# A change to a kernel

A Trainium2 kernel in Tile for eight cores. Each change is traced through the code before it is run; then its result is given, and at the end why.

## The inputs

From the reference program:

~~~python
D_MODEL = 1024
BATCH = 1
SEQ = 256
DEPTH = 2
GRID_W = 64
HEAD_DIM = 64
A_HEADS = 8
A_KV_HEADS = 2
A_GROUPS = A_HEADS // A_KV_HEADS
Q_BLOCK = 128
ROPE_THETA = 10000.0
POOL_WINDOWS = (2, 4, 8, 16)
POOL_GROUP = 128
POOL_WIDTH = POOL_GROUP * len(POOL_WINDOWS)
C_HEADS = 8
NA_ROWS = 8
NA_COLS = 16
A_Q = A_HEADS * HEAD_DIM
A_KV = A_KV_HEADS * HEAD_DIM
C_W = C_HEADS * HEAD_DIM
N_BRANCH = 3
BRANCH_WIDTH = 512
IN_WIDTHS = (A_Q, A_KV, A_KV, POOL_WIDTH, C_W, C_W, C_W, N_BRANCH * D_MODEL)
D_IN = sum(IN_WIDTHS)
D_FF = 2816
CONV_W = 3
EPS = 1e-6
kernel_name = "hybrid_gated_axial_pool_natten_encoder"
_drawn_inputs = setup_float32
def setup_float32(seed: int = 0) -> dict:
    key = jax.random.key(0)
    ks = jax.random.split(key, 20)
    n = lambda k, shape, s: jax.random.normal(k, shape, jnp.float32) * s
    L, D = DEPTH, D_MODEL
    return {
        "x": n(ks[0], (BATCH, SEQ, D), 1.0),
        "norm_mix_pre": 1.0 + n(ks[1], (L, D), 0.1),
        "norm_mix_post": 1.0 + n(ks[2], (L, D), 0.1),
        "norm_ffn_pre": 1.0 + n(ks[3], (L, D), 0.1),
        "norm_ffn_post": 1.0 + n(ks[4], (L, D), 0.1),
        "w_in": n(ks[5], (L, D, D_IN), D ** -0.5),
        "b_gate": n(ks[6], (L, N_BRANCH * D), 0.1),
        "qk_norm_q": 1.0 + n(ks[7], (L, HEAD_DIM), 0.1),
        "qk_norm_k": 1.0 + n(ks[8], (L, HEAD_DIM), 0.1),
        "w_pool": n(ks[9], (L, len(POOL_WINDOWS), POOL_GROUP, POOL_GROUP), POOL_GROUP ** -0.5),
        "pool_scale": 1.0 + n(ks[10], (L, POOL_WIDTH), 0.1),
        "rpb": n(ks[11], (L, C_HEADS, 2 * NA_ROWS - 1, 2 * NA_COLS - 1), 0.5),
        "w_branch": n(ks[12], (L, N_BRANCH, BRANCH_WIDTH, D), BRANCH_WIDTH ** -0.5),
        "w_out": n(ks[13], (L, D, D), D ** -0.5),
        "w_up": n(ks[14], (L, D, 2 * D_FF), D ** -0.5),
        "conv_w": n(ks[15], (L, CONV_W, 2 * D_FF), CONV_W ** -0.5),
        "conv_b": n(ks[16], (L, 2 * D_FF), 0.01),
        "w_down": n(ks[17], (L, D_FF, D), D_FF ** -0.5),
    }
def setup_float32(seed=0):
    import zlib
    import numpy as np
    out = dict(_drawn_inputs(seed))
    spreads = {}
    factors = {'qk_norm_q': 4.442, 'qk_norm_k': 4.386, 'conv_b': 4.959}
    for name, (base, spread) in spreads.items():
        noise = np.random.default_rng([zlib.crc32(name.encode()), seed]).standard_normal(out[name].shape)
        drawn = base * np.exp(spread * noise) if base else spread * noise
        out[name] = __import__('jax').numpy.asarray(drawn.astype(out[name].dtype))
    for name, factor in factors.items():
        out[name] = (out[name] * factor).astype(out[name].dtype)
    return out
def setup_inputs():
    return {k: jnp.asarray(v).astype(jnp.bfloat16) for k, v in setup_float32(0).items()}
~~~

## The kernel

This version passes the check below. Parts that the changes do not touch are left out, as marked.

~~~python
import numpy as np
import ml_dtypes
from concourse import mybir
import concourse.bass as bass
A = mybir.ActivationFunctionType
O = mybir.AluOpType
AX = mybir.AxisListType
BF = mybir.dt.bfloat16
F32 = mybir.dt.float32
ALL = ("core_a", "core_b", "hbm")
GROUPS = [list(range(8))]
EPS = 1e-6
# ... lines 13 to 24 left out
def _const_tables():
    cols = []
    pos = 0
    def add(name, arr):
# ... lines 29 to 33 left out
        cols.append(full)
    p = np.arange(128)
    add("ident", np.eye(128))
# ... lines 37 to 39 left out
    add("flip", flip)
    swp = np.zeros((128, 128))
    swp[p ^ 16, p] = 1
    add("swp", swp)
# ... lines 44 to 48 left out
    add("selp", sel)
    selr = np.zeros((128, 128))
    selr[rows % 16 < 4] = 1.0 / 1024
    add("selr", selr)
# ... lines 53 to 55 left out
    add("selc", selc)
# ... lines 57 to 60 left out
    add("m01", ok.astype(np.float32))
    add("mneg", np.where(ok, 0.0, NEG))
# ... lines 63 to 68 left out
    hi = np.arange(4).astype(np.float32)[None] * freq[:, None]
    lo = np.arange(64).astype(np.float32)[None] * freq[:, None]
    bh, bl = (b == 0)[:, None], (b == 1)[:, None]
    rope = np.concatenate(
        [
            np.where(bh, np.cos(hi), 0.0) * sc,
            np.where(bl, np.cos(lo), 0.0) * sc,
            np.where(bh, np.sin(hi), 0.0) * sg * sc,
            np.where(bl, np.sin(lo), 0.0) * sg * sc,
# ... lines 78 to 82 left out
    for r in range(8):
        w = (2, 4, 8, 16)[r // 2]
        tt = (r % 2) * 128 + np.arange(128)
        lo = np.clip(tt - w // 2, 0, 256)
        hi = np.clip(tt + w - w // 2, 0, 256)
        M = ((s[:, None] >= lo) & (s[:, None] < hi)) / (hi - lo)[None] - (s[:, None] == tt[None])
        mg[r] = M.reshape(2, 128, 128).transpose(1, 0, 2)
    return cb, rope, mg.astype(ml_dtypes.bfloat16)
def kernel(tc, ins, outs):
    nc = tc.nc
    out = outs[0]
    V, S, G, T = nc.vector, nc.scalar, nc.gpsimd, nc.tensor
# ... lines 95 to 101 left out
    with ExitStack() as es:
# ... lines 103 to 120 left out
        def ld(out, in_, depth=3):
# ... lines 122 to 127 left out
            big.append(d)
            return d
        ss_r = []
        for l in range(L):
            ss_r.append(sb.tile([128, 256], BF, name=f"ss_r{l}"))
# ... lines 133 to 138 left out
        fx_r = sb.tile([128, 8, 256], BF, name="fx_r")
        fs_r = sb.tile([128, 256], BF, name="fs_r")
        fo_r = [sb.tile([128, 8, 65], F32, name=f"fo_r{t}") for t in range(2)]
# ... lines 142 to 152 left out
        def ldq(out, in_):
            loadq.append(lambda: ld(out, in_))
# ... lines 155 to 159 left out
        def new_win(l):
            win.append(sb.tile([128, 8, 896], BF, name=f"win{l}", tag="win"))
# ... lines 162 to 193 left out
        def load_wup(l):
            wup.append([sb.tile([128, 8, 352], BF, name=f"wup{l}{h}", tag=f"wup{h}") for h in range(2)])
# ... lines 196 to 204 left out
        def load_wdn(l):
            wdp.append(sb.tile([128, 8, 256], BF, name=f"wdp{l}", tag="wdp"))
            wdt.append(sb.tile([96, 8, 128], BF, name=f"wdt{l}", tag="wdt"))
# ... lines 208 to 229 left out
        gfb = sb.tile([128, 128], BF, name="gfb")
# ... lines 231 to 240 left out
        G.dma_start(out=vra[0:16], in_=ins["norm_mix_pre"].rearrange("l (k c) -> (l k) c", k=8))
        for vi, nm in enumerate(("qk_norm_q", "qk_norm_k")):
            G.dma_start(out=vra[16:18, 64 * vi : 64 * vi + 64], in_=ins[nm][:, :])
        vrp = sb.tile([8, 128], BF, name="vrp")
        G.dma_start(out=vrb[0:16], in_=ins["norm_ffn_pre"].rearrange("l (k c) -> (l k) c", k=8))
        G.dma_start(out=vrb[16:18], in_=ins["norm_mix_post"][:, :])
        G.dma_start(out=vrb[18:20], in_=ins["norm_ffn_post"][:, :])
        G.dma_start(out=vrp[:], in_=ins["pool_scale"].rearrange("l (g c) -> (l g) c", g=4))
        def load_small():
            q = G
# ... lines 251 to 268 left out
        def pump(n, after=None):
            for i in range(n):
                f = loadq.pop(0)
                if i == 0 and after is not None:
                    gate[0] = after
                f()
        new_win(0)
        load_win(0, 0, 2)
        pump(2)
# ... lines 278 to 280 left out
        pump(2)
        load_braw(0, nc.sync)
        load_win(0, 4, 7)
        pump(4)
# ... lines 285 to 288 left out
        pump(len(loadq))
# ... lines 290 to 292 left out
        def fill(n):
            p = ps()
            for i in range(n):
                T.matmul(p[:], zz[:, 0:128], zz[:], start=True, stop=True)
        fill(5)
# ... lines 298 to 310 left out
        xb = sb.tile([128, 8, 256], BF, name="xb")
        x32 = sb.tile([128, 8, 256], F32, name="x32")
        xg = sb.tile([128, 8, 256], BF, name="xg")
        xf = sb.tile([128, 8, 256], BF, name="xf")
        rmg = sb.tile([128, 8, 256], BF, name="rmg", tag="rmg")
# ... lines 316 to 328 left out
        def T32(nm, **k):
            return tmp.tile([128, 256], F32, name=nm, **k)
        def gpre(l, k):
            return va[:, 8 * l + k : 8 * l + k + 1]
        def gffn(l, k):
            return vb[:, 8 * l + k : 8 * l + k + 1]
        def hold(i):
            return pp.tile([128, 512], F32, name=f"hold{i}", tag=f"hold{i}", bufs=1)
        def rope_tables(l, e):
# ... lines 338 to 340 left out
            for i in range(2):
                o = 68 * i
                e.tensor_tensor(
# ... lines 344 to 346 left out
                    O.add,
                )
        biasm = [sb.tile([128, 2, 256], BF, name=f"biasm{l}") for l in range(L)]
        def make_bias(l, e):
            for t in range(2):
# ... lines 352 to 355 left out
                e.tensor_tensor(
                    v3(biasm[l]), v3(biasm[l]), C("mneg").unsqueeze(1).broadcast_to([128, 4, 64]), O.add
# ... lines 358 to 363 left out
        def make_diag(l, e, a, b):
            if a == 0:
                dg.append(sb.tile([128, 18, 128], BF, name=f"dg{l}", tag="dg"))
# ... lines 367 to 372 left out
        def fuse_pool(l):
# ... lines 374 to 383 left out
            def finish():
# ... lines 385 to 387 left out
                S.copy(wfp[l][:].rearrange("p a b -> p (a b)"), pf[:])
            return finish
        def rstd_col():
            c = tmp.tile([128, 2], F32, name="rcol", bufs=2)
            S.activation(c[:], msc[:], A.Ln, bias=epsc[:])
            S.activation(c[:], c[:], A.Exp, scale=-0.5)
            return c
        def diag(out, c, e):
            for t in range(2):
                if e is S:
                    S.activation(out[:, t], ident, A.Copy, scale=c[:, t : t + 1])
# ... lines 399 to 408 left out
        def ecol(e):
            ec = tmp.tile([128, 2], F32, name="ec")
            V.tensor_scalar(ec[:], msc[:], EPS, EPS * EPS, O.mult, O.add)
            return diag(tmp.tile([128, 2, 128], BF, name="ed"), ec, e)
        sscr = tmp.tile([128, 1024], BF, name="sscr", tag="ot0")
        whl = sb.tile([128, 2, 8, 128], BF, name="whl", tag="rmg")
        for t in range(2):
            S.activation(sscr[:], xn[:, t], A.Square, accum_out=msc[:, t : t + 1])
        pts = [ps(BF), ps(BF)]
        def xtr(t, ks):
            for k in ks:
# ... lines 420 to 424 left out
        xtr(0, range(8))
        ptv = ps(BF)
        T.transpose(ptv[:, 0:32], vra[:, :], C("ident", 0, 32)[:, 0:32])
        xtr(1, range(8))
        fill(2)
        V.tensor_copy(va[:], ptv[:, 0:32])
        for h in range(4):
            V.tensor_copy(
                xb[:, 2 * h : 2 * h + 2].rearrange("p a b -> p (a b)"),
                pts[h // 2][:, 512 * (h % 2) : 512 * (h % 2) + 512],
            )
        def whi(k, e):
            if e is V:
                V.tensor_scalar(whl[:, 0, k], win[0][:, k, 0:128], gpre(0, k), None, O.mult)
            else:
                S.activation(whl[:, 0, k], win[0][:, k, 0:128], A.Copy, scale=gpre(0, k))
        for k in range(8):
            whi(k, S)
        for k in range(8):
            V.scalar_tensor_tensor(
                whl[:, 1, k], win[0][:, k, 0:128], gpre(0, k), whl[:, 0, k], O.mult, O.subtract
            )
        V.tensor_scalar(msc[:], msc[:], 1.0 / 1024, None, O.mult)
        ed0 = ecol(V)
        S.copy(swp32[:], C("swp"))
        for k in (0, 1, 2, 3):
            S.activation(xg[:, k], xb[:, k], A.Copy, scale=gpre(0, k))
        G.tensor_scalar(xg[:, 6], xb[:, 6], gpre(0, 6), None, O.mult)
        def rope0():
            gsp = ps()
            T.matmul(gsp[:, 0:2], swp32[:], va[:, 16:18], start=True, stop=True)
            return gsp
        def late_vectors():
            vps2 = ps(BF)
            T.transpose(vps2[:, 0:32], vrb[:, :], C("ident", 0, 32)[:, 0:32])
            T.transpose(vps2[:, 32:40], vrp[:, :], C("ident", 0, 8)[:, 0:8])
            for j in range(3):
                src = cv[:, j : 256 : 2] if j < 2 else cv[:, 256:352]
                n = 128 if j < 2 else 96
                T.transpose(vps2[0:n, 40 + 16 * j : 56 + 16 * j], src, C("ident", 0, 16)[:, 0:16])
            for t in range(2):
                T.transpose(vps2[:, 128 + 128 * t : 256 + 128 * t], xno[:, t], ident)
            return vps2
        def late_vectors1(vps2):
            S.copy(lvs[:, 0:72], vps2[:, 0:72])
            S.copy(lvs[0:96, 72:88], vps2[0:96, 72:88])
            S.copy(xown[:], vps2[:, 128:384])
        def late_vectors2(e):
            e.tensor_scalar(hb[:], vb[:, 20:26], 0.5, None, O.mult)
            e.tensor_scalar(hpm[:], vb[:, 16:18], 0.5, None, O.mult)
            e.tensor_tensor(gsq[:], vb[:, 16:20], vb[:, 16:20], O.mult)
            e.tensor_tensor(gfm[:], hpm[:], vb[:, 26:28], O.mult)
            e.tensor_tensor(gfg[:], vb[:, 18:19], vb[:, 28:29], O.mult)
            o = CB["selp"][0]
            for i, c in enumerate((0, 1, 2)):
                e.tensor_scalar(selw[:, i], cb[:, o + 16 : o + 32], gsq[:, c : c + 1], None, O.mult)
                e.tensor_tensor(selw[:, i], selw[:, i], cb[:, o : o + 16], O.add)
        selx = lambda: cb[:, CB["selp"][0] + 32 : CB["selp"][0] + 48]
        es.enter_context(nc.allow_low_precision("bf16")) if hasattr(nc, "allow_low_precision") else None
        allbufs = ys_r[:1] + yp_r[:1] + mg_r[:1] + ss_r + ac_r[0] + [mx_r, fg_r, fx_r, fs_r] + fo_r
        cc = es.enter_context(
            tc.collective(replica_groups=GROUPS, shared_outs=[b[:] for b in allbufs], sems=25)
        )
        sems = list(cc.sems)
        def bcast(dst, src, pattern="R p f -> S p R f"):
            sem = sems.pop(0)
            inc = cc.remote_dma_broadcast_einops(dst, src, remote_sem=sem, repeat=pattern)
# ... lines 492 to 498 stand in the diff
            sq = tmp.tile([128, 256], BF, name="sqmix")
            S.activation(sq[:], p[:, 0:256], A.Square, scale=scale_sq)
            p2 = ps()
            T.matmul(p2[0:16, 0:256], selx(), xm[:], start=True, stop=False)
            T.matmul(p2[0:16, 0:256], sel, sq[:], start=False, stop=True)
            pss = tmp.tile([16, 256], BF, name="pss")
            last = S.copy(pss[:], p2[0:16, 0:256])
            pay = tmp.tile([128, 256], BF, name="pay", bufs=2)
            V.tensor_scalar(pay[:], p[:, 0:256], gcol, None, O.mult)
            bcast(ssdst[:], pss[:], "R p f -> S (R p) f")
            bcast(xdst[:], pay[:])
            return pay, last
        def stats(ssr, e, mid=None):
            pr, prc = ps(), ps()
            for t in range(2):
                T.matmul(
                    prc[:, 3 * t : 3 + 3 * t], ssr[:, t * 128 : t * 128 + 128], C("selc"), start=True, stop=True
                )
            T.matmul(pr[:, 0:256], C("selr"), ssr[:], start=True, stop=True)
            pc = prc[:, 0:6].rearrange("p (t i) -> p t i", t=2)
            rc = tmp.tile([128, 2], F32, name="rc", bufs=2)
            S.activation(rc[:], pc[:, :, 0], A.Ln, bias=epsc[:])
            lr = T32("lr")
            S.activation(lr[:], pr[:, 0:256], A.Ln, bias=epsc[:])
            S.activation(rc[:], rc[:], A.Exp, scale=-0.5)
            a = tmp.tile([128, 2], F32, name="cha")
            V.tensor_tensor(a[:], pc[:, :, 1], rc[:], O.mult)
            V.tensor_tensor(a[:], a[:], pc[:, :, 2], O.add)
            e.tensor_tensor(a[:], a[:], rc[:], O.mult)
            e.tensor_tensor(msc[:], msc[:], a[:], O.add)
            r = T32("r")
            S.activation(r[:], lr[:], A.Exp, scale=-0.5)
            if mid is not None:
                mid()
            return r, rc, rstd_col()
        def xup(k, mix, r, old, new, e, t=None):
            if t is None:
                t = T32("xt0" if e is V else "xt1", bufs=2)
                e.tensor_tensor(t[:], mix[:, k], r[:], O.mult)
            e.tensor_tensor(new[:, k], old[:, k], t[:], O.add)
        def own_up(pay, r):
            t = T32("xt0", bufs=2)
            V.tensor_tensor(t[:], pay[:], r[:], O.mult)
            V.tensor_tensor(xown[:], xown[:], t[:], O.add)
        xa = {}
        RORD = list(range(8))
        for l in range(L):
            w = win[l]
            def wq(k, a, b):
                return w[:, k, a:b]
            t1s, sqa, u, sw, ff = T32("t1s"), tmp.tile([128, 256], BF, name="sqa"), T32("u"), T32("sw"), T32("ff")
            vu = tmp.tile([128, 2, 256], BF, name="vu")
            qc = tmp.tile([64, 256], BF, name="qc")
            kc = tmp.tile([64, 256], BF, name="kc")
            qa = tmp.tile([64, 256], F32, name="qa")
            ka = tmp.tile([64, 256], F32, name="ka")
            gps = [None] * 3
            vps = hold(2 if l == 0 else 0)
            def vmm(src, vp_, t):
                for k in range(8):
                    T.matmul(
                        vp_[:, t * 256 : t * 256 + 256],
                        src[:, k, t * 128 : t * 128 + 128],
                        wq(k, 256, 512),
                        start=(k == 0),
                        stop=(k == 7),
                    )
            def vev(t):
                if l == 0:
                    S.activation(vu[:, t], vps[:, t * 256 : t * 256 + 256], A.Copy, scale=rxc[:, t : t + 1])
                else:
                    S.activation(vbs[:, t], vps[:, t * 256 : t * 256 + 256], A.Copy, scale=rcx[:, t : t + 1])
                    S.activation(vu[:, t], vap[:, t * 256 : t * 256 + 256], A.Copy, scale=rxc[:, t : t + 1])
            def vadd(t):
                G.tensor_tensor(vu[:, t], vu[:, t], vbs[:, t], O.add)
            def gmm(n, ks):
                if gps[n] is None:
                    gps[n] = hold(n)
                for k in ks:
                    T.matmul(
                        gps[n][:, 0:256],
                        wq(k, 512 + 128 * n, 640 + 128 * n),
                        xg[:, k],
                        start=(k == 0),
                        stop=(k == 7),
                    )
            def gsl(ks):
                for k in ks:
                    gmm(0, [k])
                    gmm(1, [k])
            t2p = hold(1)
            if l == 0:
                t1 = ps()
                for i in range(2):
                    for k in range(8):
                        T.matmul(
                            t1[:, 0:256], whl[:, i, k], xb[:, k], start=(i == 0 and k == 0), stop=(i == 1 and k == 7)
                        )
                    if i == 0:
                        gsp = rope0()
                ed = ed0
                V.tensor_copy(gsw[:], gsp[:, 0:2])
                rope_tables(0, V)
                S.copy(t1s[:], t1[:, 0:256])
                S.activation(sqa[:], t1[:, 0:256], A.Square)
                rxc = rstd_col()
                d32 = col_diag(rxc, G)
                make_bias(0, G)
            else:
                tb = ps()
                r, rc, rxc = stats(fs_r, G)
                for k in range(8):
                    T.matmul(tb[:, 0:256], wq(k, 0, 128), fg_r[:, k], start=(k == 0), stop=(k == 7))
                vmm(fg_r, vps, 0)
                vbs = tmp.tile([128, 2, 256], BF, name="vbs")
                rcx = tmp.tile([128, 2], F32, name="rcx")
                V.tensor_tensor(t1s[:], tb[:, 0:256], r[:], O.mult)
                V.tensor_tensor(t1s[:], t1s[:], xa["t1"][:], O.add)
                S.activation(sqa[:], t1s[:], A.Square)
                for k in range(7):
                    G.tensor_tensor(rmg[:, k], fg_r[:, k], r[:], O.mult)
                ed = ecol(V)
                V.tensor_tensor(rcx[:], rc[:], rxc[:], O.mult)
                d32 = col_diag(rxc, S)
            swp, fps = ps(), ps()
            T.matmul(swp[:, 0:256], swp32[:], t1s[:], start=True, stop=True)
            T.matmul(fps[:, 0:256], blk64[:], sqa[:], start=True, stop=False)
            for t in range(2):
                T.matmul(fps[:, t * 128 : t * 128 + 128], one[:], ed[:, t], start=False, stop=(t == 1))
            S.activation(ff[:], fps[:, 0:256], A.Ln)
            S.activation(ff[:], ff[:], A.Exp, scale=-0.5)
            V.tensor_tensor(u[:], t1s[:], ropet[l][:, 0:256], O.mult)
            if l == 0:
                for k in (4, 5):
                    V.tensor_scalar(xg[:, k], xb[:, k], gpre(0, k), None, O.mult)
                lv = late_vectors()
            V.tensor_tensor(sw[:], swp[:, 0:256], ropet[l][:, 256:512], O.mult)
            V.tensor_tensor(u[:], u[:], sw[:], O.add)
            if l == 0:
                V.tensor_scalar(xg[:, 7], xb[:, 7], gpre(0, 7), None, O.mult)
            rxp = rowb(d32)
            rx = T32("rx")
            S.copy(rx[:], rxp[:, 0:256])
            for k in range(8):
                T.matmul(
                    t2p[:, 0:256], wq(k, 128, 256), (xg if l == 0 else fg_r)[:, k], start=(k == 0), stop=(k == 7)
                )
            V.tensor_tensor(qa[:], u[0:64], ff[0:64], O.mult)
            V.tensor_tensor(ka[:], u[64:128], ff[64:128], O.mult)
            if l == 1:
# ... lines 649 to 656 stand in the diff
                for k in range(2):
                    G.tensor_scalar(xf[:, k], xb[:, k], gffn(0, k), None, O.mult)
            nms = [tmp.tile([128, 2], F32, name=f"nm{br}") for br in range(2)]
            Ps = [tmp.tile([128, 2, 256], BF, name=f"P{br}") for br in range(2)]
            sms = [tmp.tile([128, 2], F32, name=f"sm{br}") for br in range(2)]
            rss = [tmp.tile([128, 2], F32, name=f"rs{br}") for br in range(2)]
            Ds = [tmp.tile([128, 2, 128], BF, name=f"D{br}") for br in range(2)]
            PTs = [tmp.tile([128, 2, 256], BF, name=f"PT{br}") for br in range(2)]
            sps, pts2 = [None, None], [None, None]
            def smax(br, t):
                V.tensor_reduce(nms[br][:, t : t + 1], sps[br][t][:, 0:256], AX.X, O.max, negate=True)
            def expo(br, t):
                S.activation(
                    Ps[br][:, t],
                    sps[br][t][:, 0:256],
                    A.Exp,
                    bias=nms[br][:, t : t + 1],
                    accum_out=sms[br][:, t : t + 1],
                )
            def dmat(br, t):
                V.reciprocal(rss[br][:, t : t + 1], sms[br][:, t : t + 1])
                V.tensor_scalar(Ds[br][:, t], ident, rss[br][:, t : t + 1], None, O.mult)
            def ptmm(br, t):
                if t == 0:
                    pts2[br] = [ps(), ps()]
                for kt in range(2):
                    T.matmul(
                        pts2[br][t][:, kt * 128 : kt * 128 + 128],
                        Ps[br][:, t, kt * 128 : kt * 128 + 128],
                        Ds[br][:, t],
                        start=True,
                        stop=True,
                    )
            def ptcp(br, t):
                o = PTs[br][:, :, t * 128 : t * 128 + 128]
                i = pts2[br][t][:, 0:256].rearrange("p (a b) -> p a b", a=2)
                if t:
                    S.copy(o, i)
                else:
                    V.tensor_copy(o, i)
            def pvmm(br, yp):
                lo = 64 - 64 * br
                for kt in range(2):
                    T.matmul(
                        yp[lo : lo + 64, 256:512], vu[:, kt, lo : lo + 64], PTs[br][:, kt], start=(kt == 0), stop=(kt == 1)
                    )
            K8, KA, KB = range(8), range(4), range(4, 8)
            ypay = tmp.tile([128, 256], BF, name="ypay")
            dpay = tmp.tile([128, 128], BF, name="dpay")
            th = tmp.tile([128, 3, 256], BF, name="th")
            sps[1] = [ps(), ps()]
            for t in range(2):
                T.matmul(sps[1][t][:, 0:256], qa[:, t * 128 : t * 128 + 128], ka[:], start=True, stop=True)
            if l == 1:
                vmm(fg_r, vps, 1)
                t2s = T32("t2s")
                V.tensor_tensor(t2s[:], t2p[:, 0:256], r[:], O.mult)
                V.tensor_tensor(t2s[:], t2s[:], xa["t2"][:], O.add)
            else:
                t2s = t2p
                vmm(xg, vps, 0)
            smax(1, 0)
            expo(1, 0)
            smax(1, 1)
            expo(1, 1)
            V.scalar_tensor_tensor(qc[:], t2s[0:64, 0:256], 0.125, rx[0:64, 0:256], O.mult, O.mult)
            V.tensor_tensor(kc[:], t2s[64:128, 0:256], rx[64:128, 0:256], O.mult)
            sps[0] = [ps(), ps()]
            for t in range(2):
                o = sps[0][t][:, 0:256]
# ... lines 727 to 736 stand in the diff
                vmm(xg, vps, 1)
            else:
                fill(1)
            smax(0, 0)
            expo(0, 0)
            dmat(1, 1)
            ptmm(1, 1)
            smax(0, 1)
            expo(0, 1)
            if l == 0:
# ... lines 747 to 798 stand in the diff
                for k in range(4, 8):
                    V.tensor_scalar(xf[:, k], xb[:, k], gffn(0, k), None, O.mult)
            za, zb, zc = ps(), ps(), ps()
            for g in range(4):
                T.matmul(
                    zb[:, 0:256].rearrange("p (a t) -> p a t", a=2),
                    wfp[l][:, g],
                    yp_r[l][:, 2 * g : 2 * g + 2],
                    start=(g == 0),
                    stop=(g == 3),
                )
            for rr in range(8):
# ... lines 811 to 829 stand in the diff
                    wk = (
                        wup[l][h][:, k, j:256:2] if j < 2 else wup[l][h][:, k, 256:352]
                    )
                    T.matmul(
                        bank[0:n, (1 - h) * 256 : (1 - h) * 256 + 256],
                        wk,
                        src[:, k],
                        start=((split or h == 1) and k == KORD[0]),
                        stop=((split or h == 0) and k == KORD[-1]),
                    )
            def upa(j, h, ks=KORD):
                if len(ups) == j:
                    ups.append(hold(j))
                upmm(ups[j], j, h, xf, False, ks)
            def uev(j):
                n = 128 if j < 2 else 96
                ua = tmp.tile([128, 2, 256], BF, name=f"ua{j}")
# ... lines 847 to 858 stand in the diff
                upa(1, 1)
# ... lines 860 to 874 stand in the diff
                load_win(1, 0, 7)
                load_win(1, 7, 10)
                load_branch(1)
                load_wo(1)
                pump(11, e3)
                load_braw(1, nc.sync)
                nc.sync.dma_start(out=gfb[:], in_=ins["norm_ffn_post"][1:2, :].broadcast_to([128, 128]))
# ... lines 882 to 892 stand in the diff
                upmm(ubk[j, h], j, h, fg_r, True)
            ubs, cps = {}, {}
            tts = {}
            def ubev(j, h):
                n = 128 if j < 2 else 96
                s = 1 - h
                tt = tmp.tile([128, 256], BF, name="tt", bufs=4)
                V.tensor_tensor(tt[0:n], ubk[j, h][0:n, s * 256 : s * 256 + 256], r[0:n], O.mult)
                V.tensor_tensor(tt[0:n], tt[0:n], uas[j][0:n, s], O.add)
                tts[j, h] = tt
            def ubfin(j, h):
                n = 128 if j < 2 else 96
                s = 1 - h
                V.tensor_tensor(ubt[j % 2][0:n, s, 1:257], tts[j, h][0:n], rfb[0:n], O.mult)
                ubs[j] = ubt[j % 2]
            def conv(j, h):
                n = 128 if j < 2 else 96
                cp = ps()
                for wi in range(3):
                    T.matmul(
                        cp[0:n, 0:256],
                        dg[l][0:n, (h * 3 + j) * 3 + wi, 0:n],
                        ubs[j][0:n, 1 - h, wi : wi + 256],
                        start=(wi == 0),
                        stop=(wi == 2),
                    )
                cps[j, h] = cp
            def gact(j):
                n = 128 if j < 2 else 96
                ge = tmp.tile([128, 256], BF, name="ge", bufs=2)
                S.activation(ge[0:n], cps[j, 1][0:n, 0:256], A.Gelu_apprx_tanh, bias=ccol(l, 1, j, 3))
                act = tmp.tile([128, 256], BF, name="act", bufs=2)
                ai = V.scalar_tensor_tensor(act[0:n], cps[j, 0][0:n, 0:256], ccol(l, 0, j, 3), ge[0:n], O.add, O.mult)
                bcast(ac_r[l][j][:], act[0:n])
                return ai
            def xs(ks, e):
                for k in ks:
                    xup(k, mx_r, r, old, new, e)
            def xgc(ks):
                if l == 0:
                    for k in ks:
                        S.activation(xg[:, k], x32[:, k], A.Copy, scale=gpre(1, k))
            upb(0, 1)
# ... lines 936 to 941 stand in the diff
            S.copy(rfb[:], rfp[:, 0:256])
            S.preload_act_table_set(GEL)
            ubev(0, 0)
            xs((7, 6, 5, 4), G)
            ubfin(0, 1)
            ubfin(0, 0)
            ubev(1, 1)
            upb(1, 0)
            conv(0, 1)
            conv(0, 0)
            ubfin(1, 1)
# ... lines 953 to 959 stand in the diff
            conv(1, 0)
            xs((3, 2), G)
            xgc((7, 6))
            upb(2, 1)
            ubev(2, 1)
            ubfin(2, 1)
            upb(2, 0)
# ... lines 967 to 978 stand in the diff
            if l == 0:
                own_up(pay, r)
                w1 = win[1]
                fp = ps()
                def dmm(j):
                    for rr in range(8):
                        T.matmul(
                            fp[:, 0:256],
                            wdn(j, rr),
                            ac_r[l][j][:, rr],
                            start=(j == 0 and rr == 0),
                            stop=(j == 2 and rr == 7),
# ... lines 991 to 1008 stand in the diff
                    for k in range(8):
                        T.matmul(
                            vap[:, t * 256 : t * 256 + 256],
                            xg[:, k, t * 128 : t * 128 + 128],
                            w1[:, k, 256:512],
                            start=(k == 0),
                            stop=(k == 7),
                        )
                make_bias(1, V)
            else:
# ... lines 1019 to 1025 stand in the diff
                                fp[t][:, 0:128],
                                ac_r[l][j][:, rr, t * 128 : t * 128 + 128],
                                wdn(j, rr),
# ... lines 1029 to 1040 stand in the diff
                    for k in range(8):
                        T.transpose(pt[:, k * 128 : k * 128 + 128], xb[:, k, t * 128 : t * 128 + 128], ident)
                    if t:
# ... lines 1044 to 1060 stand in the diff
~~~

## The check

Each version is built for the chip and then run in the instruction-level simulator with its race detector on. The run must end, and the outputs must be finite and agree with the reference within bounds. A version can fail by a data race, a semaphore race, a deadlock, NaN or inf, wrong values, a read of memory that it has not written, or a refusal by the build. The simulator fills memory that was never written with NaN and refuses most reads of bytes that still belong to an earlier tile. Tile gives a tile its slot at its first write; tiles of one tag take their slots in the order in which the code first writes them, while other ready work may be reordered; a deadlock over slots is found when the kernel is built.

## Change 1, to the kernel above

~~~diff
--- before.py
+++ after.py
@@ -492,7 +492,7 @@
             cc.wait_inc(sem, inc, acquire=[dst])
         def send_post(p, scale_sq, gcol, g2, sel, ssdst, xdst):
             payg = tmp.tile([128, 256], BF, name="payg")
-            V.tensor_scalar(payg[:], p[:, 0:256], g2, None, O.mult)
+            S.activation(payg[:], p[:, 0:256], A.Copy, scale=g2)
             bcast(fg_r[:], payg[:])
             xm = tmp.tile([128, 256], BF, name="xm")
             V.scalar_tensor_tensor(xm[:], p[:, 0:256], gcol, xown[:], O.mult, O.mult)
@@ -649,8 +649,12 @@
                 vev(0)
                 vadd(0)
                 G.tensor_tensor(rmg[:, 7], fg_r[:, 7], r[:], O.mult)
-                for k in range(4):
-                    G.tensor_tensor(xg[:, k], xg[:, k], rmg[:, k], O.add)
+                def xgadd(ks):
+                    for k in ks:
+                        G.tensor_tensor(xg[:, k], xg[:, k], rmg[:, k], O.add)
+                xgadd((0, 1))
+                vadd(1)
+                xgadd((2, 3))
             else:
                 late_vectors1(lv)
                 late_vectors2(G)
@@ -727,10 +731,6 @@
                 T.matmul(o, C("flip"), biasm[l][:, t], start=True, stop=False)
                 T.matmul(o, qc[:, t * 128 : t * 128 + 128], kc[:], start=False, stop=True)
             vev(0 if l == 0 else 1)
-            if l == 1:
-                vadd(1)
-                for k in range(4, 8):
-                    G.tensor_tensor(xg[:, k], xg[:, k], rmg[:, k], O.add)
             dmat(1, 0)
             ptmm(1, 0)
             if l == 0:
@@ -747,52 +747,56 @@
                 vev(1)
             ptcp(1, 0)
             ptcp(1, 1)
+            dmat(0, 0)
+            ptmm(0, 0)
+            dmat(0, 1)
+            ptmm(0, 1)
+            ptcp(0, 0)
             ypd = ps()
             for t in range(2):
                 T.matmul(ypd[:, 0:128], vu[:, t, 128:256], mgt[:, t], start=(t == 0), stop=(t == 1))
-            dmat(0, 0)
-            ptmm(0, 0)
             V.tensor_copy(dpay[:], ypd[:, 0:128])
             bcast(yp_r[l][:], dpay[:])
-            dmat(0, 1)
-            ptmm(0, 1)
             pvmm(1, ypd)
-            fill(1)
-            ptcp(0, 0)
+            gmm(0, KA)
             ptcp(0, 1)
             S.copy(ypay[0:64], ypd[0:64, 256:512])
             bcast(ys_r[l][0:64], ypay[0:64])
             pvmm(0, ypd)
             e1 = V.tensor_copy(ypay[64:128], ypd[64:128, 256:512])
             bcast(ys_r[l][64:128], ypay[64:128])
-            pump(4, e1)
+            pump(4 if l == 0 else 6, e1)
             S.preload_act_table_set(GEL)
             def gfin(n):
                 gt = T32("gt", bufs=2)
                 V.tensor_tensor(gt[:], gps[n][:, 0:256], rx[:], O.mult)
                 S.activation(th[:, n], gt[:], A.Tanh, bias=hb[:, 3 * l + n : 3 * l + n + 1], scale=0.5)
+            if l == 1:
+                for q in (2, 3):
+                    V.tensor_tensor(
+                        xg[:, 2 * q : 2 * q + 2], xg[:, 2 * q : 2 * q + 2], rmg[:, 2 * q : 2 * q + 2], O.add
+                    )
             fuse2 = fuse_pool(l)
             if l == 0:
-                for k in range(4, 8):
-                    V.tensor_scalar(xf[:, k], xb[:, k], gffn(0, k), None, O.mult)
                 for k in (2, 3):
                     G.tensor_scalar(xf[:, k], xb[:, k], gffn(0, k), None, O.mult)
                 rope_tables(1, G)
             else:
                 for k in (7, 6, 5, 4, 3):
                     xup(k, fx_r, r, x32, x32, G)
-                xup(0, fx_r, r, x32, x32, V)
-            gmm(1, K8)
+            gmm(1, KA)
+            gmm(0, KB)
+            gfin(0)
+            gmm(1, KB)
+            fuse2()
             gfin(1)
-            gmm(0, K8)
-            fuse2()
-            gfin(0)
             gmm(2, K8)
             if l == 1:
-                xup(1, fx_r, r, x32, x32, V)
+                xup(0, fx_r, r, x32, x32, V)
             gfin(2)
             if l == 1:
-                for k in (7, 6, 0, 5):
+                xup(1, fx_r, r, x32, x32, V)
+                for k in (7, 6, 5, 0, 4, 1, 3):
                     S.activation(xf[:, k], x32[:, k], A.Copy, scale=gffn(1, k))
             S.preload_act_table_set(NLE)
             if l == 0:
@@ -811,19 +815,21 @@
                 T.matmul(za[:, 0:256], wbac[l][0:64, rr], ys_r[l][0:64, rr], start=(rr == 0), stop=(rr == 7))
             for rr in range(8):
                 T.matmul(zc[:, 0:256], wbac[l][64:128, rr], ys_r[l][64:128, rr], start=(rr == 0), stop=(rr == 7))
-            ms = []
-            for n, z in ((1, zb), (0, za), (2, zc)):
-                m = T32(f"m{n}")
-                V.scalar_tensor_tensor(m[:], th[:, n], 1.0, z[:, 0:256], O.add, O.mult)
-                ms.append(m)
-                if n == 0:
-                    V.tensor_tensor(ms[0][:], ms[0][:], ms[1][:], O.add)
+            ms = [T32(f"m{n}") for n in range(3)]
+            zs = (za, zb, zc)
+            def mz(n):
+                V.scalar_tensor_tensor(ms[n][:], th[:, n], 1.0, zs[n][:, 0:256], O.add, O.mult)
+            mz(1)
+            mz(0)
+            mz(2)
+            V.tensor_tensor(ms[0][:], ms[0][:], ms[1][:], O.add)
             mpay = tmp.tile([128, 256], BF, name="mpay")
             e2 = V.tensor_tensor(mpay[:], ms[0][:], ms[2][:], O.add)
             bcast(mg_r[l][:], mpay[:])
-            pump(2, e2)
+            if l == 0:
+                pump(2, e2)
             ups, uas, ubk = [], [], {}
-            KORD = (7, 6, 0, 5, 1, 4, 3, 2)
+            KORD = (7, 6, 5, 0, 4, 1, 3, 2)
             def upmm(bank, j, h, src, split=False, ks=KORD):
                 n = 128 if j < 2 else 96
                 for k in ks:
@@ -847,12 +853,14 @@
                 S.copy(ua[0:n].rearrange("p a b -> p (a b)"), ups[j][0:n])
                 uas.append(ua)
             if l == 0:
+                for k in range(4, 8):
+                    V.tensor_scalar(xf[:, k], xb[:, k], gffn(0, k), None, O.mult)
                 make_diag(0, V, 0, 9)
                 make_diag(0, G, 9, 18)
             else:
                 xup(2, fx_r, r, x32, x32, V)
                 own_up(pay, r)
-                for k in (1, 4, 3, 2):
+                for k in (2,):
                     S.activation(xf[:, k], x32[:, k], A.Copy, scale=gffn(1, k))
             if l == 0:
                 upa(0, 1)
@@ -860,15 +868,17 @@
                 upa(2, 1)
             else:
                 for j in range(3):
-                    upa(j, 1, KORD[:4])
+                    upa(j, 1, KORD[:5])
+                for j in range(2):
+                    upa(j, 1, KORD[5:])
             mp = ps()
             for rr in range(8):
                 T.matmul(mp[:, 0:256], wo[l][:, rr], mg_r[l][:, rr], start=(rr == 0), stop=(rr == 7))
             if l == 0:
                 fill(3)
             else:
-                for j in range(2):
-                    upa(j, 1, KORD[4:])
+                upa(2, 1, KORD[5:])
+                upa(0, 0, KORD[:5])
             pay, e3 = send_post(mp, 0.5, hpm[:, l : l + 1], gfm[:, l : l + 1], selw[:, l], ss_r[l], mx_r)
             if l == 0:
                 new_win(1)
@@ -882,11 +892,11 @@
             else:
                 pump(3, e3)
                 make_diag(1, V, 0, 18)
-                upa(2, 1, KORD[4:])
-            upa(0, 0)
+            upa(0, 0, KORD if l == 0 else KORD[5:])
             uev(0)
-            upa(1, 0)
-            r, rc, rfc = stats(ss_r[l], V, lambda: uev(1))
+            if l == 1:
+                upa(1, 0)
+            r, rc, rfc = stats(ss_r[l], V, (lambda: uev(1)) if l == 1 else None)
             old, new = (xb, x32) if l == 0 else (x32, xb)
             def upb(j, h):
                 ubk[j, h] = ps() if h else hold(j)
@@ -936,6 +946,9 @@
             upb(0, 0)
             d32 = col_diag(rfc, V)
             ubev(0, 1)
+            if l == 0:
+                upa(1, 0)
+                uev(1)
             upb(1, 1)
             rfp = rowb(d32)
             rfb = tmp.tile([128, 256], BF, name="rfb")
@@ -953,7 +966,7 @@
             ubev(1, 0)
             ubfin(1, 0)
             gact(0)
-            xs((0,), V)
+            xs((0, 1), V)
             upa(2, 0)
             uev(2)
             conv(1, 1)
@@ -967,12 +980,11 @@
             ubev(2, 0)
             ubfin(2, 0)
             gact(1)
-            xgc((5, 0))
+            xgc((5, 0, 4, 1, 3))
             conv(2, 1)
             conv(2, 0)
-            xs((1,), V)
             e4 = gact(2)
-            xgc((4, 3, 2, 1))
+            xgc((2,))
             S.preload_act_table_set(NLE)
             def wdn(j, rr):
                 return wdp[l][:, rr, 128 * j : 128 * j + 128] if j < 2 else wdt[l][:, rr]
@@ -991,18 +1003,21 @@
                         )
                 def apart(nm, c):
                     p = ps()
-                    for k in (7, 6, 5, 0, 4, 3, 2, 1):
-                        T.matmul(p[:, 0:256], w1[:, k, c : c + 128], xg[:, k], start=(k == 7), stop=(k == 1))
+                    for k in KORD:
+                        T.matmul(
+                            p[:, 0:256], w1[:, k, c : c + 128], xg[:, k], start=(k == KORD[0]), stop=(k == KORD[-1])
+                        )
                     xa[nm] = T32("xa" + nm)
-                    S.copy(xa[nm][:], p[:, 0:256])
+                    return lambda: S.copy(xa[nm][:], p[:, 0:256])
                 dmm(0)
-                apart("t1", 0)
+                apart("t1", 0)()
                 dmm(1)
                 dmm(2)
                 load_wup(1)
                 load_wdn(1)
-                apart("t2", 128)
+                t2cp = apart("t2", 128)
                 pay, e5 = send_post(fp, 1.0, vb[:, 18:19], gfg[:], selw[:, 2], fs_r, fx_r)
+                t2cp()
                 pump(10, e5)
                 vap = hold(2)
                 for t in range(2):
@@ -1019,7 +1034,7 @@
                 fp = [ps(), ps()]
                 payo = [tmp.tile([128, 65], F32, name=f"payo{t}") for t in range(2)]
                 scr = tmp.tile([128, 128], F32, name="scr")
-                for j in range(3):
+                def dmt(j):
                     for t in range(2):
                         for rr in range(8):
                             T.matmul(
@@ -1029,12 +1044,7 @@
                                 start=(j == 0 and rr == 0),
                                 stop=(j == 2 and rr == 7),
                             )
-                    if j < 2:
-                        fill(2)
-                for t in range(2):
-                    V.tensor_tensor(payo[t][:, 0:64].bitcast(BF), fp[t][:, 0:128], gfb[:], O.mult)
-                    S.activation(scr[:], fp[t][:, 0:128], A.Square, accum_out=payo[t][:, 64:65])
-                    bcast(fo_r[t][:], payo[t][:])
+                dmt(0)
                 x1n = sb.tile([128, 2, 1024], BF, name="x1n", tag="xn")
                 for t in range(2):
                     pt = ps(BF)
@@ -1044,17 +1054,42 @@
                         S.copy(x1n[:, t], pt[:])
                     else:
                         V.tensor_copy(x1n[:, t], pt[:])
+                dmt(1)
+                dmt(2)
+                for t in range(2):
+                    S.activation(scr[:], fp[t][:, 0:128], A.Square, accum_out=payo[t][:, 64:65])
+                    V.tensor_tensor(payo[t][:, 0:64].bitcast(BF), fp[t][:, 0:128], gfb[:], O.mult)
+                    bcast(fo_r[t][:], payo[t][:])
                 ots = [tmp.tile([128, 8, 128], BF, name=f"ot{t}", tag=f"ot{t}") for t in range(2)]
-                for t in range(2):
+                fo = [fo_r[t][:].bitcast(BF) for t in range(2)]
+                x1v = [x1n[:, t].rearrange("p (r c) -> p r c", r=8) for t in range(2)]
+                rns = []
+                def osum(t):
                     ssn = tmp.tile([128, 1], F32, name="ssn", bufs=2)
                     V.tensor_reduce(ssn[:], fo_r[t][:, :, 64], AX.X, O.add)
                     rn = tmp.tile([128, 1], F32, name="rnn", bufs=2)
                     S.activation(rn[:], ssn[:], A.Ln, bias=epsc[:], scale=1.0 / 1024)
                     S.activation(rn[:], rn[:], A.Exp, scale=-0.5)
-                    fo = fo_r[t][:].bitcast(BF)
-                    x1v = x1n[:, t].rearrange("p (r c) -> p r c", r=8)
-                    lo, hi = slice(0, 4), slice(4, 8)
-                    S.activation(ots[t][:, hi], fo[:, hi, 0:128], A.Copy, scale=rn[:])
-                    V.scalar_tensor_tensor(ots[t][:, lo], fo[:, lo, 0:128], rn[:], x1v[:, lo], O.mult, O.add)
-                    V.tensor_tensor(ots[t][:, hi], ots[t][:, hi], x1v[:, hi], O.add)
-                    nc.sync.dma_start(out=out[0, 128 * t : 128 * t + 128], in_=ots[t][:])
+                    rns.append(rn)
+                def oact(t, sl):
+                    S.activation(ots[t][:, sl], fo[t][:, sl, 0:128], A.Copy, scale=rns[t][:])
+                def ofma(t, sl):
+                    V.scalar_tensor_tensor(
+                        ots[t][:, sl], fo[t][:, sl, 0:128], rns[t][:], x1v[t][:, sl], O.mult, O.add
+                    )
+                def oadd(t, sl):
+                    V.tensor_tensor(ots[t][:, sl], ots[t][:, sl], x1v[t][:, sl], O.add)
+                def ost(t, sl, a, b):
+                    nc.sync.dma_start(out=out[0, 128 * t : 128 * t + 128, 128 * a : 128 * b], in_=ots[t][:, sl])
+                lo, hi = slice(0, 4), slice(4, 8)
+                osum(0)
+                ofma(0, lo)
+                osum(1)
+                oact(0, hi)
+                oadd(0, hi)
+                ost(0, slice(0, 8), 0, 8)
+                ofma(1, lo)
+                ost(1, lo, 0, 4)
+                oact(1, hi)
+                oadd(1, hi)
+                ost(1, hi, 4, 8)
~~~

### Trace

1. The hunks, in order.
- `send_post`: `payg` moves from V to S (reads PSUM `p`, scale `g2`).
- Line 649, l=1: the `xg[0..3]` adds become `xgadd`, and `vadd(1)` is inserted between them (`vu`, `vbs`).
- Line 727: the old l=1 block `vadd(1)` plus G adds of `xg[4..7]` is deleted.
- Line 747: `dmat/ptmm(0,*)` go ahead of `ypd`; `gmm(0, KA)` replaces a `fill(1)`; pump 4 becomes 6 for l=1; V adds `xg[4..7]` in pairs; gate matmuls are split in KA/KB; the `xf` orders change.
- Line 811: `ms`/`mz` restated; `pump(2, e2)` only for l=0; `KORD` reordered.
- Lines 847 to 892: `xf[4..7]` for l=0 placed later; `upa` calls split; `upa(1,0)` and `uev(1)` moved for l=0.
- Lines 936 to 967: l=0 `upa(1,0)`, `uev(1)` after `ubev(0,1)`; `xs((0, 1), V)`; `xgc` regrouped.
- Line 991: `apart` returns its copy as a lambda; the `t2` copy follows `send_post`.
- Lines 1019 to 1060: `dmt(j)`, transposes between, output split into helpers and three stores.

2. `S.activation(payg[:], p[:, 0:256], A.Copy, scale=g2)`. Is it legal? ScalarE reads PSUM and writes bf16 to SBUF, and the Trainium skill's ScalarE page gives scale as a per-partition pointer operand. `g2` is a [128,1] column of `gfm` or `gfg`, written in `late_vectors2` at l=0. Closed.

3. The l=1 block after hunk two runs: `vev(0)`, `vadd(0)`, `rmg[:, 7]`, `xgadd((0, 1))`, `vadd(1)`, `xgadd((2, 3))`. What does `vadd(1)` read? `G.tensor_tensor(vu[:, t], vu[:, t], vbs[:, t], O.add)` with t=1 reads `vu[:, 1]` and `vbs[:, 1]`. The only printed writer of `vbs[:, 1]` is `vev(1)`: `S.activation(vbs[:, t], vps[...], A.Copy, scale=rcx...)`, which also writes `vu[:, 1]` from `vap`.

4. Where is `vev(1)` at l=1? The sole call is `vev(0 if l == 0 else 1)`, which stands after the `sps[0]` score matmuls, far below line 649. The other printed `vev(1)` follows `vmm(xg, vps, 1)` and lies in an l=0 branch. Its source is later too: `vmm(fg_r, vps, 1)` is issued under `if l == 1:` after the `sps[1]` matmuls. The hunk covers the old lines 649 to 656 whole, starting `vev(0)`, so no unseen line hides between `if l == 1:` and the `else`.

5. Could an earlier iteration have filled those bytes? At l=1 `vu = tmp.tile(...)` is a new tile; its half 0 is written by `vev(0)`, so it has its slot, and half 1 has no write. If the slot is that of l=0's `vu`, half 1 still holds that tile's bytes. `vbs = tmp.tile([128, 2, 256], BF, name="vbs")` is created only at l=1, so there half 1 has never been written under that name. Only half 0 has been, by `vev(0)`.

6. Could the scheduler move `vadd(1)` behind `vev(1)`? Dependencies follow the written order: `vadd(1)` comes first, so `vev(1)` is a later writer of `vu[:, 1]` and `vbs[:, 1]` and must wait for the read (write after read). The order is therefore fixed the wrong way round on every schedule. Even if the read were let through, `vev(1)` would afterwards overwrite `vu[:, 1]` with the `vap` part alone, and the `vbs` part would never be added, because hunk three removed the later `vadd(1)`. The values for `pvmm` would then be wrong as well.

7. Slots, since a deadlock would be met at build. Three banks go to `hold0..2`, so at most five remain for `ps()`; its real `bufs` is in a left-out line. First writes run `sps[1]` two, `sps[0]` two, `pts2[1]` two, `pts2[0]` two, `ypd`. With five slots the first `pts2[0]` bank takes the second `sps[1]` bank, freed by `expo(1, 1)`; the second takes `sps[0][0]`, freed by `expo(0, 0)`; `ypd` takes `sps[0][1]`, freed by `expo(0, 1)`. All these readers stand earlier. No cycle there.

8. `gmm(0, KA)` opens `hold(0)` earlier. At l=1 `vps` is also `hold(0)`, last read by `vev(1)`, which precedes it. `gmm(1, KA)` takes `hold(1)`, last used by `t2p`, whose readers (`t2s`, or `qc`/`kc` at l=0) precede. Groups 0 and 1 interleave, but sit in different banks, so each start clears only its own bank. Closed.

9. `xg[4..7]` at l=1: V adds `rmg[4..7]` in pairs before `gmm(1, KA)` and before `gmm(0, KB)`, the first reader of k=4. `gmm(0, KA)` reads k=0..3, which `xgadd` has written. Closed.

10. `xf` at l=1: (7,6,5,0,4,1,3) come after `xup(0)`, `xup(1)` and the G updates of 7..3; k=2 follows `xup(2)`. `upa(j, 1, KORD[:5])` reads 7,6,5,0,4; the rest 1,3,2. Bank j starts only with h=1 and stops with h=0 at the last k; `upa(0, 0, KORD[:5])` follows the complete `upa(0, 1)`. Pumps at l=1 total 6+3=9 against 4+2+3=9. Closed.

11. l=0: `uev(1)` comes before `ubev(1, 1)`, which reads `uas[1]`, and before `upb(1, 0)`, which takes `hold(1)`. `uas` is still appended in order 0,1,2. `xs((0, 1), V)` precedes the `xgc` that reads x32[1]. Closed.

12. The tail: `dmt(0)` to `dmt(2)` keep start at j=0 and stop at j=2 in two separate banks; the transposes write other `ps(BF)` banks. `rns[0]` and `rns[1]` sit in a two-slot tag. The three stores cover columns 0 to 1024 for t=0, then 0 to 512 and 512 to 1024 for t=1, each after its writes. Closed.

13. One fault stands: at l=1 `vadd(1)` reads halves of `vu` and `vbs` that the current tiles have not written. It is certain on every schedule and is met before its later effect, the missing `vbs` term. Unwritten memory is NaN in the simulator, so a NaN report is the nearest alternative. The forecast is a refused read of unwritten or stale tile bytes.

Verdict before the run: it reads memory that it has not written, or goes out of bounds (chance of passing: 3 in 100).

### Result

The version read memory that it had not written, or went out of bounds.

~~~text
concourse.bass_interp.WorkerFailure: Worker process crashed during simulation: 1 (exit code 1), 2 (exit code 1), 4 (exit code 1), 5 (exit code 1), 6 (exit code 1), 7 (exit code 1), 8 (exit code 1)
Worker 1 raised RuntimeError: Attempt to read data for sbuf tensor vu_1024 (id: 171) accessed memory that's potentially conflicting with
- vu_308 (line 550, id: 84)
(The other workers' errors are in this exception's `raised`, and on stderr.)
~~~

## Trying a fix

Steps 3 to 6 found this fault. In the message `vu_1024` is the second layer's `vu`, read by the early `vadd(1)`; `vu_308` (line 550) is likely the first layer's, whose bytes half 1 still holds. `vadd(1)` has to follow the `vev(1)` that writes both operands.

~~~diff
--- before.py
+++ after.py
@@ -654,5 +654,4 @@
                         G.tensor_tensor(xg[:, k], xg[:, k], rmg[:, k], O.add)
                 xgadd((0, 1))
-                vadd(1)
                 xgadd((2, 3))
             else:
@@ -732,4 +731,6 @@
                 T.matmul(o, qc[:, t * 128 : t * 128 + 128], kc[:], start=False, stop=True)
             vev(0 if l == 0 else 1)
+            if l == 1:
+                vadd(1)
             dmat(1, 0)
             ptmm(1, 0)
~~~

`vev(1)` now writes half 1 of `vu` and `vbs` before `vadd(1)` reads them, and the sum is complete before the `ypd` matmuls and `pvmm` read `vu`. No tile or bank is added, and `xgadd` and the paired additions on V stay. What could remain is a fault in the tail or in the bank order that the early stop hid; steps 7 to 12 found none. Chance of passing: 88 in 100.

The patched version passed the check.

The run confirms that `vadd(1)` behind `vev(0 if l == 0 else 1)` cures the fault, and that no second one showed in the simulator; the patched version was not run on a chip. No more order is added than the read needs. The patch gives up the place of `vadd(1)` between the two `xgadd` calls: the adds of `xg[2]` and `xg[3]` now stand before it. The paired adds of `xg[4..7]` on V stay.

## Why change 1 failed

A read takes its dependencies from the writes that stand before it in the written code. A write to one half of a tile does not cover the other half, and a later write only waits for the read. Before the change, the deleted l=1 block protected these lines: its `vadd(1)` stood directly behind the call that makes `vev(1)`.

A chip would be harmed (not run): `vev(1)` overwrites `vu[:, 1]` with the `vap` part alone, and `pvmm` then uses values without the `vbs` term.

The trace in hindsight. The forecast before the run was right, and steps 3, 4 and 6 decided it. Step 5's condition about a reused slot is settled by the message, which names an earlier `vu`; so is the last step's NaN alternative, since the read was refused. The message does not mention `vbs`. Step 7 assumes five `ps()` slots, its count being in a left-out line, as it says. Step 10's pump totals, 6+3=9 against 4+2+3=9, recount correctly.

Step 7 is false for l=1 in its list of first writes: the `fill(1)` in the `else:` branch after `ptmm(1, 0)` also takes a `ps()` bank, before `ptmm(1, 1)` writes its own. With five slots the later tiles then need not take the banks that step 7 lists: the bank of `fill(1)`, which nobody reads, is free again after its matmul, and the others are freed by the `expo` calls and `ptcp(1, 0)`. Those readers also stand earlier, so its conclusion of no cycle holds, and the patched version, which leaves these lines alone, was built and passed.

To carry over. When a change moves an accumulating add earlier, find for each slice it reads the call that writes that slice before it, and in the same loop iteration where the tile is made anew in each; a write to the other half of the tile does not cover it.
